# Two-layer trunk merging spatial-gating, latent-attention and relative-bias attention branches

A Trainium2 kernel in Tile, and a series of changes to it. Each change is traced through the code, then its result is given.

The kernel runs two layers over 512 rows of width 1024. Each layer norms and transposes the rows into `A_h` and `A_l`, computes a spatial gating branch, a latent attention branch with rotary columns and a relative-bias attention branch, merges them through gates into `mrg`, and projects and adds the result to the rows. Every float32 matmul operand is split into a high and a low float32r part, so a product takes up to three TensorE matmuls into PSUM, with ScalarE and VectorE evacuating and GpSimd doing masks, `pow` and some elementwise work. The attention loop over `i` interleaves head blocks with generator units taken from `units` by a credit count. Semaphores follow from overlapping tile accesses, slots follow from tags and `bufs`, and `after` plus the `Ordered` wrappers add queue-order edges, the latter only while `strict[0]` is set inside `first_down`.

## The inputs

The reference program's inputs, by name, type and shape:

~~~text
x: float32 [1, 512, 1024]
w_in: float32 [2, 1024, 7584]
pre_g: float32 [2, 1024]
post_g: float32 [2, 1024]
sgu_ln_g: float32 [2, 512]
sgu_ln_b: float32 [2, 512]
sgu_w: float32 [2, 8, 128, 128]
sgu_b: float32 [2, 8, 128]
mla_q_norm_g: float32 [2, 256]
mla_kv_norm_g: float32 [2, 128]
mla_w_uq: float32 [2, 256, 768]
mla_w_ukv: float32 [2, 128, 1024]
ca_rel_bias: float32 [2, 8, 257]
w_branch: float32 [2, 3, 512, 1024]
gate_b: float32 [2, 3, 1024]
w_out: float32 [2, 1024, 1024]
~~~

## The kernel

This version passes the check below.

~~~python
from contextlib import ExitStack
import concourse.bass as bass
import concourse.tile as tile
from concourse import bass_utils, mybir
from concourse.masks import make_identity
from concourse._compat import with_exitstack
F32 = mybir.dt.float32
F32R = mybir.dt.float32r
AF = mybir.ActivationFunctionType
ALU = mybir.AluOpType
AX = mybir.AxisListType
PSUM = bass.MemoryType.PSUM
P = 128
L = 2
D = 1024
S = 512
KT = D // P
TB = S // P
BW = 512
BT = BW // P
H = 8
QK = 96
NOPE = 64
ROPE = 32
HALF = ROPE // 2
EPS = 1e-6
NEG = -1e30
PTS = 384
LAG = 3
RATES = ((8, 3.55), (18, 3.24), (26, 3.3), (32, 3.85), (35, 4.48), (40, 4.84), (99, 3.55))
def f32(ap):
    return ap.bitcast(F32)
@with_exitstack
def trunk_kernel(ctx, tc, x, wtm, wqd, wrv, wqk, wfm, wgate, wbr, wout,
                 cols, post_g, ln_g, ln_b, sgu_wt, rel, csnd, out):
    nc = tc.nc
    strict = [False]
    class Ordered:
        def __init__(self, engine):
            self.engine, self.last = engine, None
        def __getattr__(self, name):
            f = getattr(self.engine, name)
            def call(*args, **kw):
                i = f(*args, **kw)
                if strict[0]:
                    if self.last is not None:
                        after(i, self.last)
                    self.last = i
                return i
            return call
    v_, s_, g_, t_ = [Ordered(e) for e in (nc.vector, nc.scalar, nc.gpsimd, nc.tensor)]
    cst = ctx.enter_context(tc.tile_pool(name="cst", bufs=1))
    wp = ctx.enter_context(tc.tile_pool(name="wp", bufs=4))
    wk = ctx.enter_context(tc.tile_pool(name="wk", bufs=1))
    sm = ctx.enter_context(tc.tile_pool(name="sm", bufs=4))
    cs = ctx.enter_context(tc.tile_pool(name="cs", bufs=1))
    psm = ctx.enter_context(tc.tile_pool(name="psm", bufs=3, space=PSUM))
    pss = ctx.enter_context(tc.tile_pool(name="pss", bufs=2, space=PSUM))
    pst = ctx.enter_context(tc.tile_pool(name="pst", bufs=2, space=PSUM))
    pso = ctx.enter_context(tc.tile_pool(name="pso", bufs=1, space=PSUM))
    dr = ctx.enter_context(tc.tile_pool(name="dr", bufs=1, space=bass.MemoryType.DRAM))
    A_h = cst.tile([P, KT, S], F32R, name="A_h")
    A_l = cst.tile([P, KT, S], F32R, name="A_l")
    mrg = cst.tile([P, KT, S], F32, name="mrg")
    YT = cst.tile([P, TB, BW], F32, name="YT")
    X = cst.tile([P, 2 * BT, S], F32R, name="X")
    QR = mrg[:, 5:7, :].rearrange("p a (c d) -> p (a c) d", d=256)
    krp = YT[:, :, 384:384 + ROPE]
    csn = YT[:, :, 416:448]
    cos, sin = csn[:, :, 0:HALF], csn[:, :, HALF:ROPE]
    vt = cst.tile([P, TB, 2 * BW], F32R, name="vt")
    PT_h = cst.tile([P, TB * PTS + P], F32R, name="PT_h")
    PT_l = cst.tile([P, TB * PTS + P], F32R, name="PT_l")
    x1 = dr.tile([S, D], F32, name="x1")
    ident = cs.tile([P, P], F32, name="ident")
    make_identity(nc, ident)
    mhalf = cs.tile([P, 1], F32, name="mhalf")
    g_.memset(mhalf, -0.5)
    ZB = 3 * PTS + 2 * P
    g_.memset(PT_h[:, ZB:ZB + P].bitcast(F32), 0.0)
    g_.memset(PT_l[:, ZB:ZB + P].bitcast(F32), 0.0)
    cnt = [0]
    def split_w(src_ap, cols, pool=True):
        return split_raw(load_raw(src_ap, cols), cols, pool)
    def load_raw(src_ap, cols):
        raw = wp.tile([P, 1024], F32, name="wraw", tag="wraw", bufs=3)
        nc.sync.dma_start(out=raw[:, :cols], in_=src_ap)
        return raw
    def after(ins, first):
        tc.add_manual_dep(ins.ins, first.ins.name,
                          mybir.DependencyInfo(mybir.DependencyClass.NoSync, mybir.DependencyReason.DATA),
                          reason="order in the queue")
    def split_raw(raw, cols, pool, first=None):
        hi = wp.tile([P, 1024], F32R, name="whi", tag="whi", bufs=4)
        lo = wp.tile([P, 1024], F32R, name="wlo", tag="wlo", bufs=4)
        s_.copy(out=hi[:, :cols], in_=raw[:, :cols])
        e = v_
        if pool:
            cnt[0] += 1
            e = g_ if cnt[0] % 2 == 0 else v_
        i = e.tensor_tensor(out=lo[:, :cols], in0=raw[:, :cols], in1=f32(hi[:, :cols]), op=ALU.subtract)
        if first is not None:
            after(i, first)
        return hi, lo
    def mm3(ps, lh, ll, rh, rl, start, stop):
        t_.matmul(out=ps, lhsT=lh, rhs=rh, start=start, stop=False)
        t_.matmul(out=ps, lhsT=lh, rhs=rl, start=False, stop=False)
        t_.matmul(out=ps, lhsT=ll, rhs=rh, start=False, stop=stop)
    def main():
        return psm.tile([P, S], F32, name="pm", tag="pm")
    def tpsum():
        return pst.tile([P, S], F32, name="pt", tag="pt")
    def small(tag, n, bufs=4):
        return sm.tile([P, n], F32, name=tag, tag=tag, bufs=bufs)
    def rstd_of(ssum, n):
        r = small("rs", 2)
        g_.tensor_scalar(out=r[:, 1:2], in0=ssum, scalar1=1.0 / n, scalar2=EPS, op0=ALU.mult, op1=ALU.add)
        g_.tensor_tensor(out=r[:, 0:1], in0=r[:, 1:2], in1=mhalf[:, 0:1], op=ALU.pow)
        return r
    def rstd_rows(ss):
        r = small("rs", 2)
        v_.scalar_tensor_tensor(out=r[:, 1:2], in0=ss[:, 0:1], scalar=EPS, in1=ss[:, 1:2], op0=ALU.add, op1=ALU.add)
        g_.tensor_tensor(out=r[:, 0:1], in0=r[:, 1:2], in1=mhalf[:, 0:1], op=ALU.pow)
        return r
    def x_rows(tb):
        return mrg[:, 2 * tb:2 * tb + 2, :]
    def qtile(nm):
        return wk.tile([P, S], F32R, name=nm, tag="qk", bufs=12)
    def bk_t(n):
        return wk.tile([P, n], F32, name="bk", tag="bk", bufs=2)
    def tmp_t():
        return wk.tile([P, S], F32, name="tmp", tag="tmp", bufs=3)
    def p_t(qb):
        return wk.tile([P, (qb + 1) * P], F32, name=f"pp{qb}", tag=f"pp{qb}", bufs=1)
    def norm_x(tb, c):
        xr = x_rows(tb)
        ss = small("ss", 2)
        j = tmp_t()
        for hf in range(2):
            s_.activation(out=j, in_=xr[:, hf, :], func=AF.Square, scale=D ** -0.5, accum_out=ss[:, hf:hf + 1])
        r = rstd_rows(ss)
        for hf in range(2):
            xs = tmp_t()
            i = v_.tensor_scalar(out=xs, in0=xr[:, hf, :], scalar1=r[:, 0:1], scalar2=None, op0=ALU.mult)
            pt = tpsum()
            for k in range(4):
                t_.transpose(pt[:, k * P:(k + 1) * P], xs[:, k * P:(k + 1) * P], ident)
            for k in range(4):
                d = hf * 4 + k
                sl = (slice(None), d, slice(tb * P, (tb + 1) * P))
                pg = c["pre"][:, d:d + 1]
                s_.activation(out=A_h[sl], in_=pt[:, k * P:(k + 1) * P], func=AF.Copy, scale=pg)
                v_.scalar_tensor_tensor(out=A_l[sl], in0=pt[:, k * P:(k + 1) * P], scalar=pg,
                                        in1=f32(A_h[sl]), op0=ALU.mult, op1=ALU.subtract)
        return i
    def pre_rows(c):
        ts = []
        for hf in range(2):
            pt = tpsum()
            for k in range(4):
                t_.transpose(pt[:, k * P:(k + 1) * P],
                             c["pre"][:, hf * 4 + k:hf * 4 + k + 1].broadcast_to([P, P]), ident)
            ts.append(f_tile("pre"))
            (v_.tensor_copy if hf == 0 else s_.copy)(out=ts[hf], in_=pt)
        return ts
    def f_tile(nm):
        return wk.tile([P, S], F32, name=nm, tag="qk", bufs=12)
    def row_squares(tb):
        ss = small("ss", 2)
        for hf in range(2):
            s_.activation(out=f_tile("sq"), in_=x_rows(tb)[:, hf, :], func=AF.Square, scale=D ** -0.5,
                          accum_out=ss[:, hf:hf + 1])
        return ss
    def row_scale(tb, r, pre):
        xs = [f_tile("xs"), f_tile("xs")]
        for hf in range(2):
            v_.scalar_tensor_tensor(out=xs[hf], in0=x_rows(tb)[:, hf, :], scalar=r[:, 0:1], in1=pre[hf],
                                    op0=ALU.mult, op1=ALU.mult)
        return xs
    def row_turn(tb, rows):
        for hf, xs in enumerate(rows):
            pt = tpsum()
            for k in range(4):
                t_.transpose(pt[:, k * P:(k + 1) * P], xs[:, k * P:(k + 1) * P], ident)
            pv = pt.rearrange("p (k t) -> p k t", k=4)
            sl = (slice(None), slice(hf * 4, hf * 4 + 4), slice(tb * P, (tb + 1) * P))
            s_.copy(out=A_h[sl], in_=pv)
            v_.tensor_tensor(out=A_l[sl], in0=pv, in1=f32(A_h[sl]), op=ALU.subtract)
    def load_consts(l):
        t = cs.tile([P, 4 * KT + H + 3], F32, name=f"col_{l}")
        nc.sync.dma_start(out=t, in_=cols[l])
        c = {"pre": t[:, 0:KT], "gb": t[:, KT:4 * KT], "sb": t[:, 4 * KT:4 * KT + H], "mg": t[:, 4 * KT + H:]}
        c["gbh"] = cs.tile([P, 3 * KT], F32, name=f"gbh_{l}")
        c["op"] = g_.tensor_scalar(out=c["gbh"], in0=c["gb"], scalar1=0.5, scalar2=None, op0=ALU.mult)
        return c
    def tm_unit(pieces, n, tb, c0=0, c1=None, mid=None):
        c1 = n if c1 is None else c1
        ps = main()
        tbs = slice(tb * P, (tb + 1) * P)
        for j, (hi, lo) in enumerate(pieces):
            for kk in range(2):
                kt = 2 * j + kk
                cs = slice(kk * n + c0, kk * n + c1)
                mm3(ps[:, :c1 - c0], A_h[:, kt, tbs], A_l[:, kt, tbs], hi[:, cs], lo[:, cs], kt == 0, kt == KT - 1)
            if j == 1 and mid is not None:
                mid()
        return ps
    def fm_unit(src, done):
        hi, lo = split_w(src, 1024)
        ps = main()
        for kt in range(KT):
            mm3(ps, hi[:, kt * P:(kt + 1) * P], lo[:, kt * P:(kt + 1) * P],
                A_h[:, kt, :], A_l[:, kt, :], kt == 0, kt == KT - 1)
            if kt == KT // 2 - 1:
                yield 2.56
        done(ps)
        yield 2.56
    def split_ps(hi, lo, ps, scale=None):
        if scale is None:
            s_.copy(out=hi, in_=ps)
            v_.tensor_tensor(out=lo, in0=ps, in1=f32(hi), op=ALU.subtract)
        else:
            s_.activation(out=hi, in_=ps, func=AF.Copy, scale=scale)
            v_.scalar_tensor_tensor(out=lo, in0=ps, scalar=scale, in1=f32(hi), op0=ALU.mult, op1=ALU.subtract)
    def silu2(ps, long):
        th = tmp_t()
        s_.activation(out=th, in_=ps, func=AF.Tanh, scale=0.5)
        zs = wk.tile([P, S], F32, name="zs", tag="zs", bufs=2) if long else th
        v_.scalar_tensor_tensor(out=zs, in0=th, scalar=1.0, in1=ps, op0=ALU.add, op1=ALU.mult)
        return zs
    def yb_pair():
        return (wk.tile([P, S], F32R, name="ybh", tag="ybh", bufs=4),
                wk.tile([P, S], F32R, name="ybl", tag="ybl", bufs=4))
    def x_pair(k):
        return X[:, k, :], X[:, BT + k, :]
    def gate_units(l, c, i, ys, last):
        for m in range(KT):
            ths = []
            def tanh(ps):
                th = tmp_t()
                s_.activation(out=th, in_=ps, func=AF.Tanh, scale=0.5,
                              bias=c["gbh"][:, i * KT + m:i * KT + m + 1])
                ths.append(th)
            yield from fm_unit(wgate[l, i * KT + m], tanh)
            th = ths[0]
            bh, bl = split_w(wbr[l, i, m], BW)
            pb = main()
            for kt in range(BT):
                mm3(pb, bh[:, kt * P:(kt + 1) * P], bl[:, kt * P:(kt + 1) * P],
                    ys[kt][0], ys[kt][1], kt == 0, kt == BT - 1)
            if i == 0:
                v_.scalar_tensor_tensor(out=mrg[:, m, :], in0=th, scalar=1.0, in1=pb, op0=ALU.add, op1=ALU.mult)
            else:
                v_.scalar_tensor_tensor(out=th, in0=th, scalar=1.0, in1=pb, op0=ALU.add, op1=ALU.mult)
                e = v_ if last else g_
                e.tensor_tensor(out=mrg[:, m, :], in0=mrg[:, m, :], in1=th, op=ALU.add)
            yield 2.56
    last_v = [None]
    def sgu_v(l):
        lng = wk.tile([P, S], F32, name="lng", tag="zs", bufs=2)
        lnb = wk.tile([P, S], F32, name="lnb", tag="zs", bufs=2)
        nc.sync.dma_start(out=lng, in_=ln_g[l:l + 1, :].broadcast_to([P, BW]))
        nc.sync.dma_start(out=lnb, in_=ln_b[l:l + 1, :].broadcast_to([P, BW]))
        pv = [split_w(wtm[l, 0, j], 1024, False) for j in range(4)]
        for tb in range(TB):
            ps = tm_unit(pv, BW, tb)
            st = small("bn", 10, 2)
            mv, r = st[:, 6:8], st[:, 9:10]
            v_.bn_stats(out=st[:, 0:6], in_=ps)
            v_.bn_aggr(out=mv, in_=st[:, 0:6])
            g_.tensor_scalar(out=st[:, 8:9], in0=mv[:, 1:2], scalar1=EPS, scalar2=None, op0=ALU.add)
            g_.tensor_tensor(out=r, in0=st[:, 8:9], in1=mhalf[:, 0:1], op=ALU.pow)
            vn = tmp_t()
            v_.scalar_tensor_tensor(out=vn, in0=ps, scalar=mv[:, 0:1], in1=lng, op0=ALU.subtract, op1=ALU.mult)
            v_.scalar_tensor_tensor(out=vn, in0=vn, scalar=r, in1=lnb, op0=ALU.mult, op1=ALU.add)
            hi, lo = x_pair(tb)
            last_v[0] = s_.copy(out=hi, in_=vn)
            v_.tensor_tensor(out=lo, in0=vn, in1=f32(hi), op=ALU.subtract)
            yield 5.1
    def sgu_w(l):
        raw = wp.tile([P, 1024], F32, name="wraw", tag="wraw", bufs=3)
        nc.sync.dma_start(out=raw, in_=sgu_wt[l])
        i = g_.affine_select(out=raw.rearrange("p (g t) -> p g t", g=H), in_=raw.rearrange("p (g t) -> p g t", g=H),
                         pattern=[[0, H], [1, P]], compare_op=ALU.is_ge, fill=0.0, base=0, channel_multiplier=-1)
        after(i, g_.last)
        return raw, i
    def sgu_w_split(raw):
        wh, wl = PT_h[:, 0:1024], PT_l[:, 0:1024]
        after(s_.copy(out=wh, in_=raw), last_v[0])
        v_.tensor_tensor(out=wl, in0=raw, in1=f32(wh), op=ALU.subtract)
    def sgu_mix(l, c):
        wh, wl = PT_h[:, 0:1024], PT_l[:, 0:1024]
        for g in range(H):
            gs = slice(g * P, (g + 1) * P)
            cs = slice(g * 64, (g + 1) * 64)
            ps = pss.tile([P, S], F32, name="ps_s", tag="ps_s")
            po = ps[:, 0:TB * 64].rearrange("p (b c) -> p b c", b=TB)
            mm3(po, wh[:, gs], wl[:, gs], X[:, 0:BT, cs], X[:, BT:2 * BT, cs], True, True)
            s_.activation(out=mrg[:, 0:TB, cs], in_=po, func=AF.Identity, bias=c["sb"][:, g:g + 1])
            if g % 4 == 3:
                yield 1.3
    def sgu_u(l):
        pu = [split_w(wtm[l, 1, j], 1024, False) for j in range(4)]
        for tb in range(TB):
            ps = tm_unit(pu, BW, tb)
            v_.tensor_tensor(out=mrg[:, tb, :], in0=ps, in1=mrg[:, tb, :], op=ALU.mult)
            yield 5.1
    def sgu_zy(l, ys):
        pz = [split_w(wtm[l, 2, j], 1024, False) for j in range(4)]
        def turn(tb):
            pt = tpsum()
            for k in range(BT):
                t_.transpose(pt[:, k * P:(k + 1) * P], mrg[:, tb, k * P:(k + 1) * P], ident)
            tbs = slice(tb * P, (tb + 1) * P)
            split_ps(X[:, 0:BT, tbs], X[:, BT:2 * BT, tbs], pt.rearrange("p (k t) -> p k t", k=BT))
        for tb in range(TB):
            ps = tm_unit(pz, BW, tb)
            if tb > 0:
                turn(tb - 1)
            zs = silu2(ps, False)
            v_.tensor_tensor(out=mrg[:, tb, :], in0=mrg[:, tb, :], in1=zs, op=ALU.mult)
            yield 5.4
        ys += [x_pair(k) for k in range(BT)]
        turn(TB - 1)
        yield 0.4
    def ca_qk(l, kind, p, qk):
        a, b = qtile("qa"), qtile("qb")
        kl = (qtile("kl"), qtile("kl")) if kind else None
        qk[(kind, p)] = (a, b, kl)
        lo, hi = slice(0, 64), slice(64, 128)
        def done(ps):
            if kind == 0:
                for t, r, o in ((a, lo, hi), (b, hi, lo)):
                    s_.activation(out=t[r], in_=ps[r], func=AF.Copy, scale=0.125)
                    v_.scalar_tensor_tensor(out=t[o], in0=ps[r], scalar=0.125, in1=f32(t[r]),
                                            op0=ALU.mult, op1=ALU.subtract)
            else:
                for t, u, r, o in ((a, kl[0], lo, hi), (b, kl[1], hi, lo)):
                    s_.copy(out=t[r], in_=ps[r])
                    v_.tensor_tensor(out=u[r], in0=ps[r], in1=f32(t[r]), op=ALU.subtract)
                    s_.copy(out=t[o], in_=ps[r])
                    g_.tensor_copy(out=u[o], in_=u[r])
        yield from fm_unit(wfm[l, kind * 4 + p], done)
    def z_unit(l, kind, p, zd):
        def done(ps):
            zd[p] = silu2(ps, True)
        yield from fm_unit(wfm[l, kind * 4 + p], done)
    def norm_p(pp, n, se, rc):
        v_.reciprocal(out=rc, in_=se)
        v_.tensor_scalar(out=pp[:, :n], in0=pp[:, :n], scalar1=rc, scalar2=None, op0=ALU.mult)
    def turn_p(pp, qb):
        n = (qb + 1) * P
        pt = tpsum()
        for kb in range(qb + 1):
            t_.transpose(pt[:, kb * P:(kb + 1) * P], pp[:, kb * P:(kb + 1) * P], ident)
        src = pt[:, :n].rearrange("p (k q) -> p k q", k=qb + 1)
        def dst(T):
            b = T[:, qb * P:(qb + 1) * P]
            return bass.AP(b.tensor, b.offset, [list(b.ap[0]), [PTS, qb + 1], [1, P]])
        s_.copy(out=dst(PT_h), in_=src)
        v_.tensor_tensor(out=dst(PT_l), in0=src, in1=f32(dst(PT_h)), op=ALU.subtract)
    def av(h):
        po = pso.tile([P, S], F32, name="po", tag="po")
        for kb in range(TB):
            q0 = min(kb, 2) * P
            n = S - q0
            o = kb * PTS + q0
            lv = vt[:, kb, h * P:(h + 1) * P]
            t_.matmul(out=po[:, q0:], lhsT=lv, rhs=PT_h[:, o:o + n], start=kb == 0, stop=False)
            t_.matmul(out=po[:, q0:], lhsT=lv, rhs=PT_l[:, o:o + n], start=False, stop=kb == TB - 1)
        return po
    def add_halves(po, yo, j):
        tt = tmp_t()
        s_.copy(out=tt[0:64], in_=po[64:128])
        v_.tensor_tensor(out=yo[64 * j:64 * j + 64], in0=po[0:64], in1=tt[0:64], op=ALU.add)
    def finish_y(yo, zs, y, e):
        e.tensor_tensor(out=yo, in0=yo, in1=zs, op=ALU.mult)
        s_.copy(out=y[0], in_=yo)
        v_.tensor_tensor(out=y[1], in0=yo, in1=f32(y[0]), op=ALU.subtract)
        return y
    def split_v(tb, hs, ps_v, nh):
        dv = vt[:, tb, hs * P:(hs + nh) * P].rearrange("p (h s c) -> p h s c", s=2, c=64)
        s_.copy(out=dv[:, :, 0, :], in_=ps_v)
        v_.tensor_tensor(out=dv[:, :, 1, :], in0=ps_v, in1=f32(dv[:, :, 0, :]), op=ALU.subtract)
    def ca_v(l):
        pc = [split_w(wtm[l, 3, j], 1024, False) for j in range(4)]
        for tb in range(TB):
            ps = tm_unit(pc, BW, tb)
            split_v(tb, 0, ps.rearrange("p (h c) -> p h c", c=64), H)
            yield 5.1
    def ca_bias(l, h):
        bias = bk_t(S)
        nc.sync.dma_start(out=bias, in_=rel[l, h])
        g_.memset(bias[0:64, S - 64:S], NEG)
        return bias
    def ca_p(h, qb, q, k, bias):
        j = h % 2
        qs = slice(qb * P, (qb + 1) * P)
        n = (qb + 1) * P
        nn = max(n, 256)
        ps = pss.tile([P, S], F32, name="ps_s", tag="ps_s")
        t_.matmul(out=ps[:, :nn], lhsT=q[j][:, qs], rhs=k[j][:, :nn], start=True, stop=False)
        t_.matmul(out=ps[:, :nn], lhsT=q[j][:, qs], rhs=k[2][j][:, :nn], start=False, stop=True)
        pp = p_t(qb)
        st = small("st", 4)
        mx, nm, se = st[:, 0:1], st[:, 1:2], st[:, 2:3]
        v_.tensor_tensor_reduce(out=pp[:, :n], in0=ps[:, :n], in1=bias[:, S - n:S], scale=1.0, scalar=-3e38,
                                op0=ALU.add, op1=ALU.max, accum_out=mx)
        v_.tensor_scalar(out=nm, in0=mx, scalar1=-1.0, scalar2=None, op0=ALU.mult)
        s_.activation(out=pp[:, :n], in_=pp[:, :n], func=AF.Exp, bias=nm, accum_out=se)
        norm_p(pp, n, st[:, 2:3], st[:, 3:4])
        return pp
    def mla_p(h, qb, t, r, krs):
        a, b, kl = t
        qs = slice(qb * P, (qb + 1) * P)
        n = (qb + 1) * P
        nn = max(n, 256)
        ps = pss.tile([P, S], F32, name="ps_s", tag="ps_s")
        t_.matmul(out=ps[:, :nn], lhsT=a[:, qs], rhs=b[:, :nn], start=True, stop=False)
        t_.matmul(out=ps[:, :nn], lhsT=a[:, qs], rhs=kl[:, :nn], start=False, stop=False)
        t_.matmul(out=ps[:, :nn], lhsT=r[:, qs], rhs=krs[:, :nn], start=False, stop=True)
        v_.memset(ps[0:64, n - 64:n], NEG)
        st = small("st", 4)
        nm, se = st[:, 1:2], st[:, 2:3]
        v_.tensor_reduce(out=nm, in_=ps[:, :n], axis=AX.X, op=ALU.max, negate=True)
        pp = p_t(qb)
        s_.activation(out=pp[:, :n], in_=ps[:, :n], func=AF.Exp, bias=nm, accum_out=se)
        norm_p(pp, n, st[:, 2:3], st[:, 3:4])
        return pp
    def rope(e, x1_, x2_, cs, sn, view):
        ts = [tmp_t(), tmp_t()]
        tv = [view(ts[i // 2][:, (i % 2) * 256:(i % 2) * 256 + 256]) for i in range(4)]
        e.tensor_tensor(out=tv[0], in0=x1_, in1=cs, op=ALU.mult)
        e.tensor_tensor(out=tv[1], in0=x2_, in1=sn, op=ALU.mult)
        e.tensor_tensor(out=tv[2], in0=x1_, in1=sn, op=ALU.mult)
        e.tensor_tensor(out=tv[3], in0=x2_, in1=cs, op=ALU.mult)
        e.tensor_tensor(out=x1_, in0=tv[0], in1=tv[1], op=ALU.subtract)
        e.tensor_tensor(out=x2_, in0=tv[2], in1=tv[3], op=ALU.add)
    def down_out(tb, ps):
        ss = small("ss", 2)
        j = tmp_t()
        s_.activation(out=j[:, 0:256], in_=ps[:, 0:256], func=AF.Square, accum_out=ss[:, 0:1])
        s_.activation(out=j[:, 256:384], in_=ps[:, 256:384], func=AF.Square, accum_out=ss[:, 1:2])
        s_.copy(out=krp[:, tb, :], in_=ps[:, 384:416])
        rq = rstd_of(ss[:, 0:1], 256)
        rk = rstd_of(ss[:, 1:2], 128)
        v_.tensor_scalar(out=YT[:, tb, 0:256], in0=ps[:, 0:256], scalar1=rq[:, 0:1], scalar2=None, op0=ALU.mult)
        v_.tensor_scalar(out=YT[:, tb, 256:384], in0=ps[:, 256:384], scalar1=rk[:, 0:1], scalar2=None,
                         op0=ALU.mult)
    def down_rope():
        rope(g_, krp[:, :, 0:HALF], krp[:, :, HALF:ROPE], cos, sin,
             lambda t: t[:, 0:64].rearrange("p (a b) -> p a b", b=HALF))
    def mla_down(l, st):
        pc = [split_w(wqd[l, j], 832, False) for j in range(4)]
        for tb in range(TB):
            down_out(tb, tm_unit(pc, 416, tb))
            yield 4.2
        down_rope()
    def split_first(raw):
        hi = wp.tile([P, 1024], F32R, name="whi", tag="whi", bufs=4)
        lo = wp.tile([P, 1024], F32R, name="wlo", tag="wlo", bufs=4)
        for t, c0, n in raw:
            s_.copy(out=hi[:, c0:c0 + n], in_=t[:, :n])
        def rest():
            for t, c0, n in raw:
                cs = slice(c0, c0 + n)
                v_.tensor_tensor(out=lo[:, cs], in0=t[:, :n], in1=f32(hi[:, cs]), op=ALU.subtract)
        return (hi, lo), rest
    def first_down(c, raws):
        strict[0] = True
        ss = row_squares(0)
        r = rstd_rows(ss)
        pre = pre_rows(c)
        xs = row_scale(0, r, pre)
        pc, rest = [], []
        for j in range(4):
            if j == 3:
                ss = row_squares(1)
            w, f = split_first(raws[j])
            pc.append(w)
            if j < 3:
                f()
            if j == 0:
                row_turn(0, xs)
        r = rstd_rows(ss)
        f()
        xs = row_scale(1, r, pre)
        ss = row_squares(2)
        r = rstd_rows(ss)
        ps = tm_unit(pc, 416, 0)
        row_turn(1, xs)
        xs = row_scale(2, r, pre)
        down_out(0, ps)
        ss = row_squares(3)
        r = rstd_rows(ss)
        xs3 = row_scale(3, r, pre)
        ps = tm_unit(pc, 416, 1, mid=lambda: row_turn(2, xs))
        down_out(1, ps)
        ps = tm_unit(pc, 416, 2, mid=lambda: row_turn(3, xs3))
        down_out(2, ps)
        ps = tm_unit(pc, 416, 3)
        strict[0] = False
        down_out(3, ps)
        down_rope()
    def mla_c(c, st):
        ct = []
        for k in range(3):
            pt = tpsum()
            for tb in range(TB):
                t_.transpose(pt[:, tb * P:(tb + 1) * P], YT[:, tb, k * P:(k + 1) * P], ident)
            y = yb_pair()
            mg = c["mg"][:, k:k + 1]
            s_.activation(out=y[0], in_=pt, func=AF.Copy, scale=mg)
            v_.scalar_tensor_tensor(out=y[1], in0=pt, scalar=mg, in1=f32(y[0]), op0=ALU.mult, op1=ALU.subtract)
            ct.append(y)
            yield 0.3
        st["ct"] = ct
    def mla_rope(l, st):
        ct = st["ct"]
        wh, wl = split_w(wrv[l], 1024, False)
        for tb in range(TB):
            tbs = slice(tb * P, (tb + 1) * P)
            ps = main()
            for kt in range(2):
                ks = slice(kt * 256, (kt + 1) * 256)
                mm3(ps[:, 0:256], ct[kt][0][:, tbs], ct[kt][1][:, tbs], wh[:, ks], wl[:, ks], kt == 0, kt == 1)
            s_.copy(out=QR[:, tb, :], in_=ps[:, 0:256])
            if tb % 2 == 1:
                yield 1.3
        qv = QR.rearrange("p t (h c) -> p t h c", c=ROPE)
        sh = [P, TB, 4, HALF]
        for hh in range(2):
            q4 = qv[:, :, hh * 4:hh * 4 + 4, :]
            rope(v_, q4[:, :, :, 0:HALF], q4[:, :, :, HALF:ROPE],
                 cos.unsqueeze(2).broadcast_to(sh), sin.unsqueeze(2).broadcast_to(sh),
                 lambda t: t.rearrange("p (a h b) -> p a h b", h=4, b=HALF))
        for tb in range(TB):
            ps = main()
            mm3(ps, ct[2][0][:, tb * P:(tb + 1) * P], ct[2][1][:, tb * P:(tb + 1) * P],
                wh[:, 512:1024], wl[:, 512:1024], True, True)
            split_v(tb, 0, ps.rearrange("p (h c) -> p h c", c=64), H)
            yield 0.64
        krs = wk.tile([P, S], F32R, name="krs", tag="bk", bufs=2)
        pt = tpsum()
        for tb in range(TB):
            t_.transpose(pt[0:ROPE, tb * P:(tb + 1) * P], krp[:, tb, :], ident)
        s_.copy(out=krs[0:32], in_=pt[0:32])
        v_.tensor_tensor(out=krs[64:96], in0=pt[0:32], in1=f32(krs[0:32]), op=ALU.subtract)
        s_.copy(out=krs[32:64], in_=pt[0:32])
        g_.tensor_copy(out=krs[96:128], in_=krs[64:96])
        st["krs"] = krs
        for hh in range(2):
            pt = tpsum()
            for tb in range(TB):
                t_.transpose(pt[:, tb * P:(tb + 1) * P], QR[:, tb, hh * P:(hh + 1) * P], ident)
            split_ps(YT[:, 2 * hh, :].bitcast(F32R), YT[:, 2 * hh + 1, :], pt, QK ** -0.5)
            yield 0.5
    def rope_stack(h, d):
        r = qtile("qr")
        hh, j = divmod(h, 4)
        rs = slice(j * 32, j * 32 + 32)
        v_.tensor_copy(out=r[0:32], in_=YT[rs, 2 * hh, :])
        s_.copy(out=r[32:64], in_=YT[rs, 2 * hh + 1, :])
        g_.tensor_copy(out=r[64:128], in_=r[0:64])
        d[h] = r
    def mla_heads(p, q, k, scale, d, rd):
        lo, hi = slice(0, 64), slice(64, 128)
        for h, r, o in ((0, lo, hi), (1, hi, lo)):
            a, b = qtile("qa"), qtile("ka")
            split_ps(a[r], a[o], q[r], scale)
            s_.copy(out=b[r], in_=k[r])
            s_.copy(out=b[o], in_=k[r])
            if h == 0:
                rope_stack(2 * p, rd)
            kl = qtile("kl")
            v_.tensor_tensor(out=kl[r], in0=k[r], in1=f32(b[r]), op=ALU.subtract)
            g_.tensor_copy(out=kl[o], in_=kl[r])
            d[2 * p + h] = (a, b, kl)
    def mla_pair(l, p, st, d, rd):
        ct = st["ct"]
        wh, wl = split_w(wqk[l, p], 384, False)
        ps = main()
        for kt in range(2):
            ks = slice(kt * P, (kt + 1) * P)
            mm3(ps, wh[:, ks], wl[:, ks], ct[kt][0], ct[kt][1], kt == 0, kt == 1)
        pk = main()
        mm3(pk, wh[:, 256:384], wl[:, 256:384], ct[2][0], ct[2][1], True, True)
        if p < 3:
            mla_heads(p, ps, pk, QK ** -0.5, d, rd)
        else:
            s_.activation(out=mrg[:, 5, :], in_=ps, func=AF.Copy, scale=QK ** -0.5)
            s_.copy(out=mrg[:, 6, :], in_=pk)
            del st["ct"]
        yield 1.92
    def run(gen):
        r = None
        for r in gen:
            pass
        return r
    def step(gen):
        return next(gen, None)
    raws = []
    for tb in range(TB):
        for hf in range(2):
            nc.sync.dma_start(out=x_rows(tb)[:, hf, :], in_=x[tb * P:(tb + 1) * P, hf * 512:(hf + 1) * 512])
        if tb == 0:
            cl = [load_consts(0)]
            raws += [[(load_raw(wqd[0, j], 832), 0, 832)] for j in range(2)]
        if tb == 1:
            raws.append([(load_raw(wqd[0, 2], 832), 0, 832)])
            raws.append([(bk_t(S), k * 416, 416) for k in range(2)])
            for t, c0, n in raws[3]:
                nc.sync.dma_start(out=t[:, :n], in_=wqd[0, 3, :, c0:c0 + n])
    dgen = None
    for l in range(L):
        c = cl[l]
        qk, zc, zb, st = {}, {}, {}, {}
        ya, yc, yb = [], [], []
        if l == 0:
            nc.sync.dma_start(out=csn, in_=csnd)
            first_down(c, raws)
            del raws
        else:
            nc.sync.dma_start(out=csn, in_=csnd)
            st = st1
        if l > 0:
            run(dgen)
        sw, op = sgu_w(l)
        vgen = sgu_v(l)
        step(vgen)
        run(mla_c(c, st))
        step(vgen)
        sgu_w_split(sw)
        run(vgen)
        if l == 0:
            cl.append(load_consts(1))
            after(cl[1]["op"], op)
        run(z_unit(l, 3, 0, zb))
        bq, br = {}, {}
        rgen = mla_rope(l, st)
        step(rgen)
        step(rgen)
        step(rgen)
        run(z_unit(l, 3, 1, zb))
        run(rgen)
        xgen = sgu_mix(l, c)
        step(xgen)
        run(mla_pair(l, 0, st, bq, br))
        run(xgen)
        ugen = sgu_u(l)
        step(ugen)
        step(ugen)
        rope_stack(1, br)
        ga = gate_units(l, c, 0, ya, False)
        gb = gate_units(l, c, 1, yb, False)
        gc = gate_units(l, c, 2, yc, True)
        def part(g, n, k=3):
            for _ in range(k * n):
                yield next(g)
        units = [(0, ugen), (3, mla_pair(l, 1, st, bq, br)), (0, sgu_zy(l, ya)),
                 (11, mla_pair(l, 2, st, bq, br)), (11, mla_pair(l, 3, st, bq, br)), (11, z_unit(l, 3, 2, zb)), (0, part(ga, 3)), (19, z_unit(l, 3, 3, zb)),
                 (0, part(ga, 2)), (26, part(ga, 1)), (27, ca_qk(l, 0, 0, qk)), (27, ca_qk(l, 1, 0, qk)),
                 (26, part(ga, 1)),
                 (31, ca_qk(l, 0, 1, qk)), (31, ca_qk(l, 1, 1, qk)), (35, ca_v(l)), (35, part(ga, 1)),
                 (35, z_unit(l, 2, 0, zc)), (39, ca_qk(l, 0, 2, qk)), (39, ca_qk(l, 1, 2, qk)), (35, part(gb, 2)),
                 (35, z_unit(l, 2, 1, zc)), (47, ca_qk(l, 0, 3, qk)), (47, ca_qk(l, 1, 3, qk)), (35, part(gb, 2)),
                 (43, z_unit(l, 2, 2, zc)), (35, part(gb, 2)), (51, z_unit(l, 2, 3, zc)), (35, part(gb, 2)),
                 (60, part(gc, 2, 1))]
        credit = 0.0
        pps, bias, yo = {}, {}, None
        NS = 16 * TB
        for i in range(NS + LAG + 1):
            h, qb = divmod(i, TB)
            if h < H:
                pps[i] = mla_p(h, qb, bq[h], br[h], st["krs"])
                if qb == TB - 1:
                    del bq[h], br[h]
            elif h < 2 * H:
                p = (h - H) // 2
                pps[i] = ca_p(h - H, qb, qk[(0, p)], qk[(1, p)], bias[h - H])
                if qb == TB - 1:
                    del bias[h - H]
                    if h % 2 == 1:
                        del qk[(0, p)], qk[(1, p)]
            if H <= h + 1 < 2 * H and qb == 1:
                bias[h + 1 - H] = ca_bias(l, h + 1 - H)
            if i == 20:
                mla_heads(3, mrg[:, 5, :], mrg[:, 6, :], None, bq, br)
            if i in (8, 16, 24):
                rope_stack(h + 1, br)
            ha, qa = divmod(i - LAG - 1, TB)
            if i > LAG and qa == TB - 1:
                p = (ha % H) // 2
                if ha % 2 == 0:
                    yo = wk.tile([P, S], F32, name="yo", tag="yo", bufs=1)
                add_halves(av(ha % H), yo, ha % 2)
                if ha % 2 == 1:
                    if ha < H:
                        yb.append(finish_y(yo, zb.pop(p), yb_pair(), g_))
                    else:
                        yc.append(finish_y(yo, zc.pop(p), x_pair(p), v_ if p == 3 else g_))
            if LAG <= i < NS + LAG:
                turn_p(pps.pop(i - LAG), (i - LAG) % TB)
            credit += next(r for n, r in RATES if i < n)
            while credit > 0 and units and units[0][0] <= i:
                t = next(units[0][1], None)
                if t is None:
                    units.pop(0)
                else:
                    credit -= t
        for u in units:
            run(u[1])
        run(gc)
        for m in range(KT):
            s_.activation(out=A_h[:, m, :], in_=mrg[:, m, :], func=AF.Copy, scale=0.25)
            v_.scalar_tensor_tensor(out=A_l[:, m, :], in0=mrg[:, m, :], scalar=0.25, in1=f32(A_h[:, m, :]),
                                    op0=ALU.mult, op1=ALU.subtract)
        pg = []
        for hf in range(2):
            t = bk_t(S)
            nc.sync.dma_start(out=t, in_=post_g[l:l + 1, hf * 512:(hf + 1) * 512].broadcast_to([P, 512]))
            pg.append(t)
        xsrc, xdst = (x, x1) if l == 0 else (x1, out)
        sss = []
        for tb in range(TB):
            nc.sync.dma_start(out=x_rows(tb), in_=xsrc[tb * P:(tb + 1) * P, :].rearrange("p (a b) -> p a b", a=2))
        for hf in range(2):
            po = [split_w(wout[l, hf, j], 1024, False) for j in range(4)]
            for tb in range(TB):
                parts = [(0, 256), (256, 512)] if (l, hf, tb) == (L - 1, 1, TB - 1) else [(0, 512)]
                if hf == 0:
                    sss.append(small("sso", 3))
                ss = sss[tb]
                o = YT[:, tb, :] if hf == 0 else tmp_t()
                for k, (c0, c1) in enumerate(parts):
                    ps = tm_unit(po, BW, tb, c0, c1)[:, :c1 - c0]
                    if hf == 1 and l < L - 1 and tb > 0:
                        norm_x(tb - 1, cl[l + 1])
                    s_.activation(out=tmp_t()[:, :c1 - c0], in_=ps, func=AF.Square, scale=D ** -0.5,
                                  accum_out=ss[:, hf + k:hf + k + 1])
                    v_.tensor_tensor(out=o[:, c0:c1], in0=ps, in1=pg[hf][:, c0:c1], op=ALU.mult)
                if hf == 0:
                    continue
                if len(parts) == 2:
                    v_.tensor_tensor(out=ss[:, 1:2], in0=ss[:, 1:2], in1=ss[:, 2:3], op=ALU.add)
                r = rstd_rows(ss)
                xr = x_rows(tb)
                for k, src in enumerate((YT[:, tb, :], o)):
                    v_.scalar_tensor_tensor(out=xr[:, k, :], in0=src, scalar=r[:, 0:1], in1=xr[:, k, :],
                                            op0=ALU.mult, op1=ALU.add)
                    nc.sync.dma_start(out=xdst[tb * P:(tb + 1) * P, k * 512:(k + 1) * 512], in_=xr[:, k, :])
        if l < L - 1:
            st1 = {}
            dgen = mla_down(l + 1, st1)
            step(dgen)
            norm_x(TB - 1, cl[l + 1])
_INS = ['x', 'wtm', 'wqd', 'wrv', 'wqk', 'wfm', 'wgate', 'wbr', 'wout', 'cols', 'post_g', 'ln_g', 'ln_b',
        'sgu_wt', 'rel', 'csnd']
_OUTS = [((512, 1024), 'float32')]
def _layout(i):
    import numpy as np
    x = np.asarray(i['x'])
    w = np.asarray(i['w_in'])
    def tm(a, n):
        K = a.shape[1]
        return a.reshape(L, K // 256, 2, P, n).transpose(0, 1, 3, 2, 4).reshape(L, K // 256, P, 2 * n)
    def fm(a):
        K, M = a.shape[1:]
        return a.reshape(L, K // P, P, M // P, P).transpose(0, 3, 2, 1, 4).reshape(L, M // P, P, K)
    r = {'x': x.reshape(S, D)}
    r['wtm'] = np.stack([tm(w[:, :, a:a + 512], 512) for a in (512, 0, 1024, 3488)], 1)
    r['wqd'] = tm(w[:, :, 1536:1952], 416)
    r['wfm'] = fm(np.concatenate([w[:, :, a:a + 512] for a in (2464, 2976, 4000, 1952)], 2))
    r['wgate'] = fm(w[:, :, 4512:])
    uq = np.asarray(i['mla_w_uq'])
    uq = np.asarray(i['mla_w_uq']).reshape(L, 2, P, H, QK).transpose(0, 2, 1, 3, 4)
    ukv = np.asarray(i['mla_w_ukv']).reshape(L, P, H, 2, 64)
    r['wrv'] = np.concatenate([uq[..., NOPE:].reshape(L, P, 512), ukv[:, :, :, 1].reshape(L, P, 512)], 2)
    r['wqk'] = np.concatenate([uq[..., :NOPE].reshape(L, P, 2, 4, P).transpose(0, 3, 1, 2, 4).reshape(L, 4, P, 256),
                               ukv[:, :, :, 0].reshape(L, P, 4, P).transpose(0, 2, 1, 3)], 3)
    wb = np.asarray(i['w_branch'])
    r['wbr'] = wb.reshape(L, 3, BT, P, KT, P).transpose(0, 1, 4, 3, 2, 5).reshape(L, 3, KT, P, BW)
    wo = np.asarray(i['w_out'])
    r['wout'] = np.stack([tm(wo[:, :, h * 512:(h + 1) * 512], 512) for h in range(2)], 1)
    def col(a):
        return a.reshape(L, -1, P).transpose(0, 2, 1)
    r['cols'] = np.concatenate([col(np.asarray(i['pre_g'])), col(np.asarray(i['gate_b']).reshape(L, 3 * D)),
                                np.asarray(i['sgu_b']).transpose(0, 2, 1), col(np.asarray(i['mla_q_norm_g'])),
                                col(np.asarray(i['mla_kv_norm_g']))], 2)
    r['post_g'] = np.asarray(i['post_g'])
    r['ln_g'] = np.asarray(i['sgu_ln_g'])
    r['ln_b'] = np.asarray(i['sgu_ln_b'])
    r['sgu_wt'] = np.asarray(i['sgu_w']).transpose(0, 3, 1, 2).reshape(L, P, H * P)
    d = 384 + np.arange(P)[:, None] - np.arange(S)[None, :]
    r['rel'] = np.asarray(i['ca_rel_bias'])[:, :, np.clip(d, -128, 128) + 128]
    inv = (np.float32(10000.0) ** (-np.arange(HALF, dtype=np.float32) / np.float32(HALF))).astype(np.float32)
    ang = np.arange(S, dtype=np.float32)[:, None] * inv[None, :]
    r['csnd'] = np.concatenate([f(ang).astype(np.float32).reshape(TB, P, HALF).transpose(1, 0, 2)
                                for f in (np.cos, np.sin)], 2)
    return r
def kernel(**inputs):
    import numpy as _np
    import concourse.bacc as _bacc
    import concourse.tile as _tile
    from concourse import mybir as _mybir
    from concourse.bass_utils import run_bass_kernel_spmd as _run
    lay = _layout(inputs)
    nc = _bacc.Bacc("TRN2", target_bir_lowering=False, num_devices=1)
    arrays, args = {}, []
    for name in _INS:
        a = _np.ascontiguousarray(lay[name])
        arrays[f"in_{name}_dram"] = a
        args.append(nc.dram_tensor(f"in_{name}_dram", a.shape, _mybir.dt.from_np(a.dtype), kind="ExternalInput").ap())
    for i, (shape, dtype) in enumerate(_OUTS):
        dt = _mybir.dt.from_np(_np.dtype(dtype))
        args.append(nc.dram_tensor(f"out_{i}_dram", shape, dt, kind="ExternalOutput").ap())
    with _tile.TileContext(nc) as tc:
        trunk_kernel(tc, *args)
    r = _run(nc, [arrays], core_ids=[0])
    return r.results[0]["out_0_dram"].reshape(1, S, D)
~~~

## The check

Each version is built for the chip and then run in the instruction-level simulator with its race detector on. The run must end, and the outputs must be finite and agree with the reference within bounds. A version can fail by a data race (a PSUM bank conflict among them), a semaphore race, a deadlock, NaN or inf, wrong values, a read of memory that it has not written, or a refusal by the build. The simulator fills memory that was never written with NaN and refuses most reads of bytes that still belong to an earlier tile. Tile gives a tile its slot at its first write; tiles of one tag take their slots in the order in which the code first writes them, while other ready work may be reordered; a deadlock over slots is found when the kernel is built.

## Change 1, to the kernel above

~~~diff
--- before.py
+++ after.py
@@ -282,7 +282,6 @@
         nc.sync.dma_start(out=raw, in_=sgu_wt[l])
         i = g_.affine_select(out=raw.rearrange("p (g t) -> p g t", g=H), in_=raw.rearrange("p (g t) -> p g t", g=H),
                          pattern=[[0, H], [1, P]], compare_op=ALU.is_ge, fill=0.0, base=0, channel_multiplier=-1)
-        after(i, g_.last)
         return raw, i
     def sgu_w_split(raw):
         wh, wl = PT_h[:, 0:1024], PT_l[:, 0:1024]
@@ -621,8 +620,8 @@
             first_down(c, raws)
             del raws
         else:
-            nc.sync.dma_start(out=csn, in_=csnd)
             st = st1
+        nc.sync.dma_start(out=csn, in_=csnd)
         if l > 0:
             run(dgen)
         sw, op = sgu_w(l)
~~~

The change drops the `after(i, g_.last)` edge on the `affine_select` in `sgu_w`, and moves the `else` branch's `csn` load below the branch, so that layer 0 issues one before and one after `first_down`. Two things are to be checked: whether `affine_select`, placed freely, closes no circular wait through `wraw` slots and `first_down`'s `pow` operations, and whether every read of `cos` and `sin` finds complete `csnd` values.

In layer 0 the tile `raw` of `sgu_w` is the fourth of tag `wraw` with `bufs=3`; `wqd[0, 3]` went into two `bk` tiles. It takes the slot of `raws[0]`, which is free once `split_first` has copied and subtracted that tile. The subtraction stands in strict order behind `xs = row_scale(0, r, pre)`, which needs the first `pow`, so the load and the `affine_select` follow that `pow` by dependency. No later `pow` feeds the split of `raws[0]`, and nothing in `first_down` reads `raw`, so any place from there on closes no circle.

`csn` is `YT[:, :, 416:448]`, and `down_out` writes only columns 0:416. The first load feeds `down_rope`. The second waits for those reads, writes the same `csnd` and precedes the reads in `mla_rope`. If it stands ahead of the `sgu_wt` load on the sync queue, `down_rope` is already placed, so the `affine_select` falls behind it. In layer 1 the load stands between `step(dgen)` and `run(dgen)`, which ends in `down_rope`.

Verdict: it passes the check.

Result: the version passed the check.

## Change 2, to the kernel above

~~~diff
--- before.py
+++ after.py
@@ -282,7 +282,6 @@
         nc.sync.dma_start(out=raw, in_=sgu_wt[l])
         i = g_.affine_select(out=raw.rearrange("p (g t) -> p g t", g=H), in_=raw.rearrange("p (g t) -> p g t", g=H),
                          pattern=[[0, H], [1, P]], compare_op=ALU.is_ge, fill=0.0, base=0, channel_multiplier=-1)
-        after(i, g_.last)
         return raw, i
     def sgu_w_split(raw):
         wh, wl = PT_h[:, 0:1024], PT_l[:, 0:1024]
~~~

The change removes the `after(i, g_.last)` edge that ordered the `affine_select` of `sgu_w` behind the last GpSimd instruction recorded in `first_down`. Two things are to be checked: whether the `affine_select` can take any place in the GpSimd queue without a circular wait through the `wraw` slots, and whether `sgu_w_split` still reads `raw` only after its load and mask are complete.

In layer 0 `raw` is the fourth `wraw` tile against `bufs=3`. Its load waits for the copy and the subtraction that `split_first` makes from `raws[0]`. The subtraction needs the first `pow`, through `xs = row_scale(0, r, pre)`, and neither needs a later one. The Trainium skill (PSUM — Partial Sum Buffer) states that GpSimd's queue is strict FIFO, so an early `affine_select` holds later `pow` operations back, but everything it waits for lies upstream of them. In layer 1 `g_.last` still names an instruction of `first_down`, and the preceding `wraw` tiles are freed by the splits of `mla_down`, which do not read the `raw` of `sgu_w`.

The load writes all 1024 columns of `raw`, the `affine_select` rewrites them in place, and the copy into `wh` and the subtraction into `wl` read them. All four touch one tile, so the overlaps alone order load, mask and split. `after(s_.copy(out=wh, in_=raw), last_v[0])` puts the copy behind the second block of `sgu_v`, whose four weight tiles cycle through the other two `wraw` slots and need no `raw`.

Verdict: it passes the check.

Result: the version passed the check.

## Change 3, on top of change 1

~~~diff
--- before.py
+++ after.py
@@ -282,6 +282,7 @@
         nc.sync.dma_start(out=raw, in_=sgu_wt[l])
         i = g_.affine_select(out=raw.rearrange("p (g t) -> p g t", g=H), in_=raw.rearrange("p (g t) -> p g t", g=H),
                          pattern=[[0, H], [1, P]], compare_op=ALU.is_ge, fill=0.0, base=0, channel_multiplier=-1)
+        after(i, g_.last)
         return raw, i
     def sgu_w_split(raw):
         wh, wl = PT_h[:, 0:1024], PT_l[:, 0:1024]
@@ -616,7 +617,6 @@
         qk, zc, zb, st = {}, {}, {}, {}
         ya, yc, yb = [], [], []
         if l == 0:
-            nc.sync.dma_start(out=csn, in_=csnd)
             first_down(c, raws)
             del raws
         else:
~~~

The change restores the `after(i, g_.last)` edge in `sgu_w` and removes the `csn` load ahead of `first_down`, leaving the one load that follows the branch. Two things are to be checked: whether the restored edge points at an instruction that never waits for the `affine_select`, and whether `csn` has been written when layer 0's `down_rope` reads `cos` and `sin`.

`g_.last` is set only while `strict[0]` is true. `strict[0] = False` stands before `down_out(3, ps)`, so the last GpSimd call recorded is the `pow` for `rk` in `down_out(2, ps)`. That `pow` needs the third `tm_unit`, its `Square` and the four split pieces of `wqd`. The tile `raw` of `sgu_w` is a fourth `wraw` tile that none of these read, so the `affine_select` waits for the `pow` and never the reverse. This place holds.

`csn` is `YT[:, :, 416:448]`. In layer 0 `down_out` writes columns 0:256 and 256:384, and `krp` covers 384:416; no line writes 416:448 before `first_down` ends. Its last call is `down_rope()`, whose first instruction, `e.tensor_tensor(out=tv[0], in0=x1_, in1=cs, op=ALU.mult)`, reads `cos` from those columns on GpSimd.

The only `csnd` load stands after the branch, so it is ordered behind that read as an overwrite and cannot feed it. The read finds columns of `YT` that nothing has written, and on a chip the rotation would use whatever bytes lie there.

Verdict: it reads memory that it has not written, or goes out of bounds.

Result: the version read memory that it had not written, or went out of bounds.

~~~text
RuntimeError: Attempt to read data for sbuf tensor YT_87 (id: 9) accessed memory that's uninitialized
~~~

## Change 4, on top of change 2

~~~diff
--- before.py
+++ after.py
@@ -278,15 +278,20 @@
             v_.tensor_tensor(out=lo, in0=vn, in1=f32(hi), op=ALU.subtract)
             yield 5.1
     def sgu_w(l):
-        raw = wp.tile([P, 1024], F32, name="wraw", tag="wraw", bufs=3)
-        nc.sync.dma_start(out=raw, in_=sgu_wt[l])
-        i = g_.affine_select(out=raw.rearrange("p (g t) -> p g t", g=H), in_=raw.rearrange("p (g t) -> p g t", g=H),
-                         pattern=[[0, H], [1, P]], compare_op=ALU.is_ge, fill=0.0, base=0, channel_multiplier=-1)
-        return raw, i
-    def sgu_w_split(raw):
-        wh, wl = PT_h[:, 0:1024], PT_l[:, 0:1024]
-        after(s_.copy(out=wh, in_=raw), last_v[0])
-        v_.tensor_tensor(out=wl, in0=raw, in1=f32(wh), op=ALU.subtract)
+        raws = []
+        for hv in range(2):
+            raws.append(f_tile("sw"))
+            nc.sync.dma_start(out=raws[hv], in_=sgu_wt[l, :, hv * 512:(hv + 1) * 512])
+            r = raws[hv].rearrange("p (g t) -> p g t", g=H // 2)
+            i = g_.affine_select(out=r, in_=r, pattern=[[0, H // 2], [1, P]], compare_op=ALU.is_ge, fill=0.0,
+                                 base=0, channel_multiplier=-1)
+            after(i, g_.last)
+        return raws, i
+    def sgu_w_split(raws):
+        for hv, raw in enumerate(raws):
+            wh, wl = [t[:, hv * 512:(hv + 1) * 512] for t in (PT_h, PT_l)]
+            after(s_.copy(out=wh, in_=raw), last_v[0])
+            v_.tensor_tensor(out=wl, in0=raw, in1=f32(wh), op=ALU.subtract)
     def sgu_mix(l, c):
         wh, wl = PT_h[:, 0:1024], PT_l[:, 0:1024]
         for g in range(H):
~~~

The change loads, masks and splits `sgu_wt` as two 512-column halves in `qk`-tagged tiles instead of one `wraw` tile, with an `after(i, g_.last)` edge on each `affine_select`. Two things are to be checked: whether the two `sw` tiles get `qk` slots in tag order without a circular wait in either layer, and whether the halves together fill `PT_h` and `PT_l` with the same masked groups.

Ahead of the `sw` tiles `first_down` writes 18 tiles of tag `qk` with `bufs=12`: eight `sq`, two `pre`, eight `xs`. A `sq` tile has no reader, the `pre` tiles end with `xs3 = row_scale(3, r, pre)`, and each `xs` pair ends with its `row_turn`. None of these waits for `sw`, so the nineteenth and twentieth tiles in tag order get slots. `g_.last` is the `pow` in `down_out(2, ps)`, which reads neither half. `sgu_w_split` frees the tiles behind the second block of `sgu_v`, which uses no `qk` tile; the next `qk` tiles come in `mla_pair`. In layer 1 the earlier holders are tiles of `ca_qk`, released by layer 0's `ca_p` matmuls.

Half `hv` carries four groups of 128 columns. The pattern `[[0, H // 2], [1, P]]` with `channel_multiplier=-1` tests column minus partition in each group, with no term for the group, so `base=0` suits both halves. The splits fill columns 0:512 and 512:1024 of `PT_h` and `PT_l`, and `sgu_mix` reads `slice(g * P, (g + 1) * P)` for `g` 0 to 7, exactly those 1024 columns.

Verdict: it passes the check.

Result: the version passed the check.

## Change 5, on top of change 4

~~~diff
--- before.py
+++ after.py
@@ -621,7 +621,6 @@
         qk, zc, zb, st = {}, {}, {}, {}
         ya, yc, yb = [], [], []
         if l == 0:
-            nc.sync.dma_start(out=csn, in_=csnd)
             first_down(c, raws)
             del raws
         else:
~~~

The change removes the `csn` load in the `l == 0` branch and keeps the one in the `else` branch. Two things are to be checked: whether `YT[:, :, 416:448]` holds `csnd` when `down_rope` and `mla_rope` read `cos` and `sin` in layer 0, and whether layer 1's load lands after layer 0's last accesses to those columns and before layer 1 reads them.

`csn` is the view `YT[:, :, 416:448]`, with `cos` and `sin` as its two halves of 16 columns. In layer 0 the writers of `YT` inside `first_down` ahead of `down_rope()` are `down_out`, on columns 0:256 and 256:384, and the copy into `krp`, on 384:416. With the branch's load gone, no line of layer 0 writes `csnd` into 416:448. `first_down` ends with `down_rope()`, and its first GpSimd instruction, `e.tensor_tensor(out=tv[0], in0=x1_, in1=cs, op=ALU.mult)`, takes `cs` from those columns. The read meets part of `YT` that was never written.

The `else` load is ordered correctly. Layer 0's output stage writes and reads all 512 columns of `YT[:, tb, :]`, `step(dgen)` touches only 0:416 of the first block, the load follows the output stage's accesses by overlap, and `run(dgen)` ends in the `down_rope` that reads it. That load belongs to layer 1, though, and layer 0's rotation comes long before it. On a chip the rotary products would use whatever bytes were left in SBUF.

Verdict: it reads memory that it has not written, or goes out of bounds.

Result: the version read memory that it had not written, or went out of bounds.

~~~text
RuntimeError: Attempt to read data for sbuf tensor YT_87 (id: 9) accessed memory that's uninitialized
~~~

## Change 6, on top of change 4

~~~diff
--- before.py
+++ after.py
@@ -649,9 +649,10 @@
         run(rgen)
         xgen = sgu_mix(l, c)
         step(xgen)
+        ugen = sgu_u(l)
+        step(ugen)
         run(mla_pair(l, 0, st, bq, br))
         run(xgen)
-        ugen = sgu_u(l)
         step(ugen)
         step(ugen)
         rope_stack(1, br)
@@ -662,7 +663,7 @@
             for _ in range(k * n):
                 yield next(g)
         units = [(0, ugen), (3, mla_pair(l, 1, st, bq, br)), (0, sgu_zy(l, ya)),
-                 (11, mla_pair(l, 2, st, bq, br)), (11, mla_pair(l, 3, st, bq, br)), (11, z_unit(l, 3, 2, zb)), (0, part(ga, 3)), (19, z_unit(l, 3, 3, zb)),
+                 (11, mla_pair(l, 2, st, bq, br)), (11, z_unit(l, 3, 2, zb)), (11, mla_pair(l, 3, st, bq, br)), (0, part(ga, 3)), (19, z_unit(l, 3, 3, zb)),
                  (0, part(ga, 2)), (26, part(ga, 1)), (27, ca_qk(l, 0, 0, qk)), (27, ca_qk(l, 1, 0, qk)),
                  (26, part(ga, 1)),
                  (31, ca_qk(l, 0, 1, qk)), (31, ca_qk(l, 1, 1, qk)), (35, ca_v(l)), (35, part(ga, 1)),
@@ -742,17 +743,30 @@
                         norm_x(tb - 1, cl[l + 1])
                     s_.activation(out=tmp_t()[:, :c1 - c0], in_=ps, func=AF.Square, scale=D ** -0.5,
                                   accum_out=ss[:, hf + k:hf + k + 1])
-                    v_.tensor_tensor(out=o[:, c0:c1], in0=ps, in1=pg[hf][:, c0:c1], op=ALU.mult)
+                    if k == 0:
+                        v_.tensor_tensor(out=o[:, c0:c1], in0=ps, in1=pg[hf][:, c0:c1], op=ALU.mult)
+                    if len(parts) == 2 and k == 0:
+                        v_.scalar_tensor_tensor(out=ss[:, 0:1], in0=ss[:, 0:1], scalar=EPS, in1=ss[:, 1:2],
+                                                op0=ALU.add, op1=ALU.add)
                 if hf == 0:
                     continue
+                xr = x_rows(tb)
                 if len(parts) == 2:
-                    v_.tensor_tensor(out=ss[:, 1:2], in0=ss[:, 1:2], in1=ss[:, 2:3], op=ALU.add)
-                r = rstd_rows(ss)
-                xr = x_rows(tb)
-                for k, src in enumerate((YT[:, tb, :], o)):
-                    v_.scalar_tensor_tensor(out=xr[:, k, :], in0=src, scalar=r[:, 0:1], in1=xr[:, k, :],
+                    r = small("rs", 2)
+                    v_.scalar_tensor_tensor(out=r[:, 1:2], in0=ss[:, 2:3], scalar=1.0, in1=ss[:, 0:1],
                                             op0=ALU.mult, op1=ALU.add)
-                    nc.sync.dma_start(out=xdst[tb * P:(tb + 1) * P, k * 512:(k + 1) * 512], in_=xr[:, k, :])
+                    g_.tensor_tensor(out=r[:, 0:1], in0=r[:, 1:2], in1=mhalf[:, 0:1], op=ALU.pow)
+                    c0, c1 = parts[1]
+                    v_.tensor_tensor(out=o[:, c0:c1], in0=ps, in1=pg[hf][:, c0:c1], op=ALU.mult)
+                    cuts = [(0, 0, 512), (1, 0, 256), (1, 256, 512)]
+                else:
+                    r = rstd_rows(ss)
+                    cuts = [(0, 0, 512), (1, 0, 512)]
+                for k, c0, c1 in cuts:
+                    src = (YT[:, tb, :] if k == 0 else o)[:, c0:c1]
+                    v_.scalar_tensor_tensor(out=xr[:, k, c0:c1], in0=src, scalar=r[:, 0:1], in1=xr[:, k, c0:c1],
+                                            op0=ALU.mult, op1=ALU.add)
+                    nc.sync.dma_start(out=xdst[tb * P:(tb + 1) * P, k * 512 + c0:k * 512 + c1], in_=xr[:, k, c0:c1])
         if l < L - 1:
             st1 = {}
             dgen = mla_down(l + 1, st1)
~~~

The change steps `ugen` once before `mla_pair(l, 0, ...)` and `run(xgen)`, swaps two entries of `units`, and reworks the last output block's norm, multiply and stores into pieces. Two things are to be checked: whether the split tail's `r` counts `EPS` and each partial sum in `ss` exactly once, and whether `mrg[:, 0, :]` holds all eight groups from `sgu_mix` before `sgu_u` multiplies it.

For the last block, `ss[:, 0:1]` first becomes itself plus `EPS` plus `ss[:, 1:2]`, and `r[:, 1:2]` then adds `ss[:, 2:3]`. `EPS` and all three sums count once. `step(xgen)` covers `g` 0 to 3, columns 0:256 of `mrg[:, 0, :]`; the early `step(ugen)` multiplies all 512, and `run(xgen)` then writes 256:512 without the factor. That is a wrong value, but it would show only in a run, and the build stops earlier.

`step(ugen)` calls `split_w` four times and fills the four `whi` slots. Every `tm_unit(pu, BW, tb)` reads all four pieces, so none is free before `tb` 3. Next, `mla_pair(l, 0, st, bq, br)` asks for a fifth `whi`, and its matmuls into `ps` and `pk` need it. Those are `pm` tiles, and the `pm` tiles of `tb` 1 to 3 come after them in tag order.

So the fifth `whi` waits for `tb` 3, `tb` 1 waits for `ps`, and `ps` waits for that `whi`. Meanwhile `mla_pair` keeps its `wraw` slot, and `krs` keeps a `bk` slot for heads that never run.

Verdict: it deadlocks.

Result: the version deadlocked.

~~~text
DeadlockException: Deadlock detected!
Tile bk_2534 (needed by I-2535, InstDMACopy from kernel.py::397) is waiting for a slot of tag 'bk' (without tag= or offset=, a tile's tag is its name) of pool 'wk' (bufs=2); all of that tag's slots are held by bk_2341, krs_778.
Tile whi_874 (needed by I-876, InstTensorCopy from kernel.py::44) is waiting for a slot of tag 'whi' (without tag= or offset=, a tile's tag is its name) of pool 'wp' (bufs=4); all of that tag's slots are held by whi_824, whi_830, whi_836, whi_842.
Tile wraw_1106 (needed by I-1107, InstDMACopy from kernel.py::87) is waiting for a slot of tag 'wraw' (without tag= or offset=, a tile's tag is its name) of pool 'wp' (bufs=3); all of that tag's slots are held by wraw_1061, wraw_1100, wraw_872.
[cut]
~~~
